# A change to a kernel

A Trainium2 kernel in raw Bass. Each change is traced through the code before it is run; then its result is given, and at the end why.

## The inputs

From the reference program:

~~~python
D_MODEL = 1024
BATCH = 1
SEQ = 512
DEPTH = 2
MLA_HEADS = 6
MLA_Q_RANK = 384
MLA_KV_RANK = 256
MLA_NOPE = 64
MLA_ROPE = 32
MLA_QK = MLA_NOPE + MLA_ROPE
MLA_V = 64
DIFF_HEADS = 4
DIFF_QK = 64
DIFF_V = 2 * DIFF_QK
GQA_HEADS = 6
GQA_KV_HEADS = 2
GQA_GROUP = GQA_HEADS // GQA_KV_HEADS
GQA_DIM = 64
GRID_W = 64
Q_BLOCK = 128
ROPE_THETA = 10000.0
EPS = 1e-6
FFN_HIDDEN = -(-(8 * D_MODEL) // (3 * 256)) * 256
IN_SIZES = [
    MLA_Q_RANK, MLA_KV_RANK, MLA_ROPE,
    DIFF_HEADS * 2 * DIFF_QK, DIFF_HEADS * 2 * DIFF_QK, DIFF_HEADS * DIFF_V,
    GQA_HEADS * GQA_DIM, GQA_KV_HEADS * GQA_DIM, GQA_KV_HEADS * GQA_DIM,
]
IN_WIDTH = sum(IN_SIZES)
IN_OFFSETS = [int(v) for v in np.cumsum(IN_SIZES)[:-1]]
MIX_WIDTH = MLA_HEADS * MLA_V + DIFF_HEADS * DIFF_V + GQA_HEADS * GQA_DIM
DEPTH_2 = 1
CTX_LEN = 256
CHUNK = 64
GLA_HEADS = 4
GLA_DK = D_MODEL // 2
GLA_DV = D_MODEL
GLA_DK_HEAD = GLA_DK // GLA_HEADS
GLA_DV_HEAD = GLA_DV // GLA_HEADS
GLA_RANK = 16
def setup_inputs(seed=0):
    out = dict(first_inputs(seed))
    for name, value in second_inputs(seed + 1).items():
        if name != "x":
            out[name + "_2"] = value
    return out
def setup_inputs(seed=0):
    import zlib
    import numpy as np
    out = dict(_drawn_inputs(seed))
    spreads = {}
    factors = {'mla_q_norm': 8.0,
     'mla_kv_norm': 5.486,
     'mla_q_gain': 8.0,
     'mla_k_gain': 8.0,
     'gqa_q_gain': 8.0,
     'gqa_k_gain': 8.0,
     'mlstm_conv_w_2': 7.554,
     'mlstm_conv_b_2': 8.0,
     'mlstm_norm_g_2': 3.428}
    for name, (base, spread) in spreads.items():
        noise = np.random.default_rng([zlib.crc32(name.encode()), seed]).standard_normal(out[name].shape)
        drawn = base * np.exp(spread * noise) if base else spread * noise
        out[name] = jnp.asarray(drawn.astype(out[name].dtype))
    for name, factor in factors.items():
        out[name] = (out[name] * factor).astype(out[name].dtype)
    return out
~~~

## The kernel

This version passes the check below. Parts that the changes do not touch are left out, as marked.

~~~python
import numpy as np
from itertools import chain
from contextlib import ExitStack
import concourse.bass as bass
from concourse import mybir
F32 = mybir.dt.float32
ALU = mybir.AluOpType
ACT = mybir.ActivationFunctionType
AX = mybir.AxisListType
D, S, L, P = 1024, 512, 2, 128
KT, TT = D // P, S // P
EPS = 1e-6
# ... lines 13 to 21 left out
NH2, DK, DV = 4, 128, 256
# ... lines 23 to 31 left out
class Program:
    def __init__(self, engine, chain=None):
        self.e, self.chain, self.seen = engine, chain, {}
    def more(self, sem, k=1):
        self.seen[sem] = self.seen.get(sem, 0) + k
        self.e.wait_ge(sem, self.seen[sem])
    def do(self, ins, sem=None):
        sem = sem or self.chain
        ins.then_inc(sem, 1)
        self.more(sem)
    def also(self, sem):
        self.e.sem_inc(sem, 1)
    def release(self, sem):
        self.also(sem)
# ... lines 46 to 54 left out
    def take(self, engine):
        self.n += 1
        engine.wait_ge(self.filled, self.n)
        return self.banks[(self.n - 1) % len(self.banks)]
def build(nc, A, out):
    ctx = ExitStack()
    with ctx:
        def sb(name, shape, dt=F32):
            return ctx.enter_context(nc.sbuf_tensor(name, shape, dt))
        def sem(name):
            return ctx.enter_context(nc.semaphore(name))
        xT = sb("xT", [P, KT, S])
        C = sb("C", [P, 2944])
        ident = sb("ident", [P, P])
        ones = sb("ones", [P, P])
# ... lines 70 to 82 left out
        bada = sb("bada", [P, 48])
        vec2 = sb("vec2", [P, 5, KT])
# ... lines 85 to 91 stand in the diff
        ssg = sb("ssg", [P, TT])
        rsg = sb("rsg", [P, TT])
# ... lines 94 to 113 left out
            R = mixing.enter_context(nc.sbuf_tensor("R", [P, 26624], F32))
# ... lines 115 to 175 left out
        N_DIFF, N_PAIR = BH * TT, (BH + GH // 2 + AH // 2) * TT
# ... lines 177 to 202 left out
        Y = R[:, 0:4096].rearrange("p (a c) -> p a c", a=KT)
        YM = R[:, 4096:8192].rearrange("p (a c) -> p a c", a=KT)
        HB = 512 + SEQ2 + 6 * 257 + 1024
        def head(h):
            o = 8192 + (h % 2) * HB
            return (R[:, o:o + 512], R[:, o + 512:o + 1280],
                    R[:, o + 1280:o + 2822].rearrange("p (a c) -> p a c", a=6),
                    R[:, o + 2822:o + 3846].rearrange("p (a c) -> p a c", a=2))
# ... lines 211 to 215 left out
        ST = R[:, g_at:g_at + 12 * 257].rearrange("p (a c) -> p a c", a=12)
# ... lines 217 to 223 left out
        W1 = R[:, 5888:5888 + 768]
        W2 = R[:, 6656:6656 + 768]
# ... lines 226 to 228 left out
        kdt = R[:, 7424:8192].rearrange("p (a c) -> p a c", a=6)
# ... lines 230 to 249 left out
        rWI = [r[:, 512:1024] for r in rows_]
# ... lines 251 to 261 stand in the diff
              R[0:NH2, m_rows + 2304:m_rows + 3072]]
# ... lines 263 to 265 left out
        LR_AT, GATES_AT = 15884, 26136
# ... lines 267 to 296 left out
        a_full, a_free = sem("a_full"), sem("a_free")
        d_full, d_free = sem("d_full"), sem("d_free")
        act_step, dve_step, pool_step = sem("act_step"), sem("dve_step"), sem("pool_step")
        setup = sem("setup")
# ... lines 301 to 306 stand in the diff
        sums_full, spread_full, inv_copied = sem("sums_full"), sem("spread_full"), sem("inv_copied")
# ... lines 308 to 342 left out
        z_ready, min_ready, ln_ready, b_ready, b2_ready = sem("z_ready"), sem("min_ready"), sem("ln_ready"), sem("b_ready"), sem("b2_ready")
# ... lines 344 to 349 stand in the diff
        emc_ready, u_permuted = sem("emc_ready"), sem("u_permuted")
# ... lines 351 to 365 left out
        before = []
# ... lines 367 to 374 left out
        W_IN = (quarter_pieces("diff_qk", c1, 2 * BH * BV)
# ... lines 376 to 407 left out
        SECOND = ([(name, h) for h in range(NH2) for name in ("qk", "v", "gate")]
                  + [("v", NH2), ("gate", NH2), ("qk", NH2)]
                  + [(name, h) for h in range(NH2 + 1, 2 * NH2) for name in ("qk", "v", "gate")])
        N_PROJ = len(SECOND)
        SECOND += [("branch", m) for m in range(KT)] + [("out", j) for j in range(4)]
        PLACE = [j % 2 for j in range(N_PROJ)] + [(0, 2, 3)[j % 3] for j in range(KT + 4)]
        def place_parts(i, raw_at=None, n=256):
            if i < 2:
                return slot(i, KT, n), *piece_parts(i, n)
            at_ = LATE_AT + (i - 2) * SLOT
            a, b = [slice(o, o + KT * n) for o in (at_, at_ + SLOT // 2)]
            return [t.rearrange("p (k c) -> p k c", k=KT) for t in (R[:, a], R_parts[:, b], R_parts[:, a])]
# ... lines 420 to 422 left out
        def second_dmas(j):
            (name, h), w = SECOND[j], A["w_in_2"][0]
            dst = place_parts(PLACE[j])[0]
            if name == "branch":
                return [(dst[:, :, n * P:(n + 1) * P], cols(w, O_BR + n * D + h * P, O_BR + n * D + (h + 1) * P)) for n in range(2)]
            if name == "out":
                return [(dst, cols(A["w_out_2"][0], h * 256, (h + 1) * 256))]
            o, h = (O_GLA, O_ML)[h // NH2], h % NH2
            if name == "qk":
                return [(dst[:, :, n * DK:(n + 1) * DK], cols(w, o[n] + h * DK, o[n] + (h + 1) * DK)) for n in range(2)]
            n = 2 if name == "v" else 3
            return [(dst, cols(w, o[n] + h * DV, o[n] + (h + 1) * DV))]
# ... lines 435 to 437 left out
        PROJECTIONS = [("q", 0), ("k", 1), ("k", 0)] + [("v", t) for t in range(6)] + [("gate", 0), ("gate", 1)]
# ... lines 439 to 481 left out
        def gla_order(d):
            return list(range(12)) if d == 0 else [3, 2, 1, 0] + list(range(11, 3, -1))
        def mlstm_order(d):
            return list(range(6)) if d == 0 else [1, 0] + list(range(5, 1, -1))
# ... lines 486 to 492 stand in the diff
                pg.do(e.tensor_copy(part, scratch))
# ... lines 494 to 502 left out
        def _(pool):
            pg = Program(pool, pool_step)
            n = 0
            def small(dst, src):
                nonlocal n
                pool.dma_start(dst, src, allow_slow_non_contiguous=True).then_inc(const_in, 16)
                n += 1
# ... lines 510 to 530 left out
            def vector(dst, src):
                nonlocal n2
                pool.dma_start(dst, src, allow_slow_non_contiguous=True).then_inc(vec_in, 16)
                n2 += 1
# ... lines 535 to 539 left out
            def more_vectors():
                vector(bada[:, :], by_feature(A["b_ada_2"][0]))
                for j, nm in enumerate(["norm1_g_2", "norm2_g_2", "final_g_2", "gla_norm_g_2", "mlstm_norm_g_2"]):
                    vector(vec2[:, j, :], by_feature(A[nm] if nm == "final_g_2" else A[nm][0]))
                for j in range(3):
                    vector(convw[:, j, :], by_feature(A["mlstm_conv_w_2"][0, j]))
# ... lines 546 to 552 stand in the diff
                high, low = piece_parts(i, n_)
                pg.more(piece_high)
                pg.do(nc.gpsimd.tensor_tensor(low, slot(i, KT, n_), high.bitcast(F32), ALU.subtract), piece_low)
# ... lines 556 to 589 left out
            between = [tables, lambda: head_gains(0), lambda: head_gains(1), vectors, lambda: feature_gains(1)]
# ... lines 591 to 615 left out
            pool.dma_start(tribias, A["c_tribias"]).then_inc(tab_in, 16)
            pool.dma_start(tri, A["c_tri"]).then_inc(tab_in, 16)
            pool.dma_start(pick, A["c_pick"]).then_inc(tab_in, 16)
            pg.do(nc.gpsimd.memset(wup, 0.0))
            for d in range(2):
                pool.dma_start(wup[d * RANK:(d + 1) * RANK, d, :], A["gla_w_up_2"][0, d]).then_inc(tab_in, 16)
            landed = [0] * 4
            def split_piece(j):
                i = PLACE[j]
                landed[i] += 16 * len(second_dmas(j))
# ... lines 626 to 632 stand in the diff
                pg.do(nc.gpsimd.tensor_copy(high, raw_))
                pg.do(nc.gpsimd.tensor_tensor(low, raw_, high.bitcast(F32), ALU.subtract), done)
# ... lines 635 to 650 stand in the diff
            fold_squares()
# ... lines 652 to 654 left out
        def _(pe):
            pp = Program(pe)
# ... lines 657 to 672 left out
            def run(steps):
                for _ in steps:
                    pass
# ... lines 676 to 702 left out
            def spread_roots(n):
                bank = db.fill(pe)
                pp.more(diag_ready)
                mm(bank[:, 0:n], ones[:, :], dg[:, 0:n], True, True).then_inc(d_full, 1)
# ... lines 707 to 718 left out
            def modulation(a):
# ... lines 720 to 722 left out
                mm(SP[1][:, 1, 0:1], ada_half(a)[:, 0:P], ones[:, 0:1], True, True).then_inc(ada_full, 1)
# ... lines 724 to 742 left out
            def attend(l):
                done = l * len(ITEMS)
                first = l * N_PAIR
                pt0, v0, ot0 = l * banks_filled(N_PAIR), l * N_DIFF, l * (N_PAIR - N_DIFF) // TT
                released = {id(D_BANKS[0]): (qk_ready, done + 3), id(D_BANKS[1]): (qk_ready, done + 4)}
                def beside(p_):
                    for item in BESIDE.get(p_, ()):
                        n = ITEMS.index(item)
                        if item == "gk":
                            pe.wait_ge(gT_ready, (l + 1) * TT)
                        if item == "mq0":
                            pe.wait_ge(aT_ready, (l + 1) * TT)
                        bank = id(ITEM_BANK[n])
                        part_transposes(l, item, released[bank])
                        released[bank] = (qk_ready, done + n + 1)
# ... lines 758 to 839 left out
            def layer(l):
# ... lines 841 to 843 left out
                for what, a, n in W_IN:
                    i = weights()
                    pp.more(piece_low)
                    high, low = piece_parts(i, n)
# ... lines 848 to 876 left out
                    if what == "latent" and n % P:
                        square_sum(0, 3, lambda k: QK[:, k, :], csq_ready, PTb[:, 0, :])
                        square_sum(3, 5, lambda k: QK[:, k, :], csq_ready, PTb[:, 1, :])
                        pe.wait_ge(a_free, rope_taken)
# ... lines 881 to 921 left out
            def ffn(l):
                before.append(len(read_by))
                if l < L:
                    pe.wait_ge(a_free, ab.n)
# ... lines 926 to 943 left out
                for q in range(NF):
# ... lines 945 to 951 left out
                    if q < FT:
                        for n, b_ in ((0, ab), (1, db)):
# ... lines 954 to 959 left out
                            if l < L and q == 0:
                                if n == 0:
                                    stream_sums(l)
                                else:
                                    pp.more(diag_ready)
                                    mm(NB[:, :], ones[:, :], dg[:, :], True, True).then_inc(spread_full, 1)
# ... lines 966 to 990 left out
            pe.wait_ge(a_free, ab.n)
            ab.banks = A_BANKS_2
            piece = 0
            XP = lambda k: (x_high(k), u_low(k))
            XcP = lambda k: (ctx_high_part(k), ctx_low_part(k))
            def job(ring_, o, pairs):
                bank = ring_.fill(pe)
                group(ring_, o(bank), pairs).then_inc(ring_.filled, 1)
# ... lines 999 to 1006 left out
            def parts_job(ring_, o, a, b, on_tile=None):
                bank = ring_.fill(pe)
                for ins in parts_steps(o(bank), a, b, on_tile):
                    pass
                ins.then_inc(ring_.filled, 1)
            def small(at_, n):
                _, high, low = small_parts(at_, n)
                return lambda k: (high[:, k, :], low[:, k, :])
            def piece_columns(j, a, n):
                _, high, low = place_parts(PLACE[j])
# ... lines 1017 to 1019 left out
            for kp in range(4):
                bank = ab.fill(pe)
                for k in range(2):
                    for t in range(CT):
                        ins = nc.tensor.transpose(bank[:, k * 256 + t * P:k * 256 + (t + 1) * P],
                                                  ctxin[:, t, (2 * kp + k) * P:(2 * kp + k + 1) * P], ident[:, :])
                ins.then_inc(a_full, 1)
            pe.wait_ge(lr_split, 1)
            parts_job(ab, lambda b: b[0:32, :], small(LR_AT, 2 * RANK), XP, lambda: pp.more(xn_ready))
# ... lines 1029 to 1035 stand in the diff
                        o, a, b = bank[:, 0:DV], lambda k: [x[:, t * P:(t + 1) * P] for x in f_(k)], piece_columns(j, 0, DV)
                    else:
# ... lines 1038 to 1046 left out
            def some(steps, n):
                for _ in range(n):
                    next(steps, None)
            def no_projections(name, m=0):
                return iter(())
            def decay_inputs(h, d):
                job(ab, lambda b: b[:, 0:256], [(wup[:, d, h * DK:(h + 1) * DK], lrT[:, 0:256])])
                job(ab, lambda b: b[:, :], [(wup[:, d, h * DK:(h + 1) * DK], lrT[:, 256:768])])
            def key_transposes(src):
                for a, n in ((0, 4), (4, 2)):
                    bank = ab.fill(pe)
                    for t in range(n):
                        ins = nc.tensor.transpose(bank[:, t * P:(t + 1) * P], src[:, (a + t) * P:(a + t + 1) * P], ident[:, :])
# ... lines 1060 to 1065 stand in the diff
                    ins = mm(bank[:, j * P:(j + 1) * P], ki[:, d, j * P:(j + 1) * P], qd[:, d, j * P:(j + 1) * P], True, True)
# ... lines 1067 to 1083 stand in the diff
                    bank = db.fill(pe)
                    mm(bank[:, 0:DV], SC[:, d, j, :], v_[:, CT + j, 0:DV], True, False)
# ... lines 1086 to 1090 left out
            def head_outputs():
                pp.more(og_normed)
                for m in range(2):
                    bank = db.fill(pe)
                    for t in range(TT):
                        ins = nc.tensor.transpose(bank[:, t * P:(t + 1) * P], og[:, t, m * P:(m + 1) * P], ident[:, :])
                    ins.then_inc(d_full, 1)
            first = projections(0)
            for name, m in PROJECTIONS[:2]:
                run(first(name, m))
# ... lines 1101 to 1137 stand in the diff
            run(nxt("k", 1))
            pp.more(rows_exp, 2)
# ... lines 1140 to 1145 left out
            def mlstm_scan(h, d, nxt):
                q_, k_, v_, _ = head(h)
# ... lines 1148 to 1154 left out
                between = nxt("v", (1, 4)[d])
# ... lines 1156 to 1172 left out
                pe.wait_ge(a_free, transposed)
                between = nxt("v", 3) if d == 0 else nxt("gate", 0)
# ... lines 1175 to 1178 left out
                pp.more(st_ready)
                for j in range(TT):
                    s_ = mlstm_order(d).index(CT + j)
# ... lines 1182 to 1188 stand in the diff
                if h == 0:
                    pe.wait_ge(emc_ready, 1)
                else:
                    nxt = projections(NH2 + h + 1) if h + 1 < NH2 else no_projections
# ... lines 1193 to 1204 left out
            for m in range(KT):
# ... lines 1206 to 1210 left out
                job(db, lambda b: b[:, :], [(branch_raw(m, 1)[:, k, :], YM[:, k, :]) for k in range(KT)])
                branch_read.append((d_full, db.n))
# ... lines 1213 to 1219 stand in the diff
            ffn(L)
            spread_roots(S)
            pp.more(xn_ready, KT)
# ... lines 1223 to 1229 left out
        def _(sp):
            sp.dma_start(ident[:, :], A["c_ident"][:, :]).then_inc(x_in[0], 16)
            for a in range(2):
                half = slice(a * D // 2, (a + 1) * D // 2)
                sp.dma_start(xin[:, :, half], A["x"][0].rearrange("(t p) c -> p t c", p=P)[:, :, half]).then_inc(x_in[a], 16)
# ... lines 1235 to 1241 left out
            def load_ffn(l):
# ... lines 1243 to 1245 left out
                else:
                    sp.wait_ge(*read_second[max(j for j in range(len(SECOND)) if PLACE[j] == 0)])
                for q in range(NF):
# ... lines 1249 to 1262 left out
                    if ada_at(l, q) is not None:
# ... lines 1264 to 1266 left out
                        sp.dma_start(ada_half(a).rearrange("p (k c) -> p k c", k=KT),
                                     cols(A["w_ada_2"][0], ADA[a][0] * P, (ADA[a][0] + 1) * P)).then_inc(ada_in[a % 2], 16)
# ... lines 1269 to 1281 left out
            def load_second(j):
# ... lines 1283 to 1285 left out
                elif i >= 2:
                    sp.wait_ge(y_ready, 2 * NH2)
                last[i] = j
                for dst, src in second_dmas(j):
                    sp.dma_start(dst, src).then_inc(piece_in[i], 16)
            def load_branch(m):
                sp.wait_ge(*(branch_read[m - 2] if m >= 2 else read_second[N_PROJ - 1]))
                for n, w in enumerate((A["w_br_gla_2"], A["w_br_mlstm_2"])):
                    sp.dma_start(branch_raw(m, n), cols(w[0], m * P, (m + 1) * P)).then_inc(br_in[m % 2], 16)
            for t in range(CT):
                sp.wait_ge(ada_read, len(ADA) - 1 + t)
                sp.dma_start(ctxin[:, t, :], A["ctx_2"][0][t * P:(t + 1) * P, :]).then_inc(ctx_in, 16)
# ... lines 1298 to 1300 left out
            sp.dma_start(small_parts(LR_AT, 2 * RANK)[0], cols(A["w_in_2"][0], O_LR, O_LR + 2 * RANK)).then_inc(lr_in, 16)
            for j in range(1, N_PROJ + 1):
                load_second(j)
                if j == 3:
                    sp.dma_start(small_parts(GATES_AT, 16)[0], cols(A["w_in_2"][0], O_GATES, O_GATES + 16)).then_inc(gates_in, 16)
# ... lines 1306 to 1318 left out
        def _(act):
# ... lines 1320 to 1327 left out
            def split_next(l):
                j = next(pieces[l], None)
                if j is not None:
                    (i, landed), n = piece_landed(l, j), W_IN[j][2]
                    act.wait_ge(w_in[i], landed)
# ... lines 1333 to 1374 left out
            def copy_out(dst, src, sem=None):
                ap.do(f(dst, src, ACT.Copy), sem)
            def scaled_out(dst, src, t, sem=None):
                ap.do(f(dst, src, ACT.Copy, scale=rt[:, t:t + 1]), sem)
            def high(l, item):
# ... lines 1380 to 1383 left out
            def attend(l):
                first, pt0 = l * N_PAIR, l * banks_filled(N_PAIR)
# ... lines 1386 to 1590 left out
            def evacuate(h, *jobs):
                q_, k_, v_, g_ = head(h)
                mlstm = h >= NH2
                for name, m in jobs:
                    if h >= 2:
                        act.wait_ge(y_ready, h - 1)
                    bank = ab.take(act)
                    if name == "v":
                        copy_out(v_[:, m, 0:DV], bank[:, 0:DV], a_free)
                    elif name == "gate":
                        ap.do(f(g_[:, m, :], bank[:, :], ACT.Sigmoid if mlstm else ACT.Silu), a_free)
                        if m == 1 and not mlstm:
                            ap.also(head_in)
                    elif mlstm:
                        a_, n = (1, 512) if name == "q" else ((515, 256), (773, 512))[m]
                        copy_out(raw[:, a_:a_ + n], bank[:, 0:n], a_free)
                        if name == "k" and m == 1:
                            ap.also(raw_ready)
                    elif name == "q":
                        ap.do(f(q_, bank[:, :], ACT.Copy, scale=float(DK) ** -0.5), a_free)
# ... lines 1611 to 1617 stand in the diff
                    bank = ab.take(act)
                    ap.do(f(W1[:, a:a + n], bank[:, 0:n], ACT.Identity, bias=bdec[:, d, h:h + 1]), a_free)
# ... lines 1620 to 1631 stand in the diff
                for a, n in ((0, 4), (4, 2)):
                    bank = ab.take(act)
                    copy_out(dst[:, a:a + n, :], bank[:, 0:n * P].rearrange("p (a c) -> p a c", a=n), a_free)
            def head_norm(scratch):
                ap.more(og_ready)
                for t in range(TT):
                    ap.do(f(scratch, og[:, t, :], ACT.Square, accum_out=ssg[:, t:t + 1]))
                ap.do(f(rsg[:, :], ssg[:, :], ACT.Sqrt, bias=eps[:, :], scale=1.0 / DV), og_root)
# ... lines 1640 to 1672 stand in the diff
                ap.do(f(q_, q_, ACT.Silu))
                ap.do(f(k_, k_, ACT.Silu), mqk_ready)
            evacuate(NH2, ("k", 0), ("k", 1))
            for d in range(2):
                ap.more(rows_ready)
                ap.do(f(rWK[d], rWK[d], ACT.Exp))
                ap.do(f(rWI[d], rWI[d], ACT.Exp))
                ap.do(f(mrow[:, d, 3, :], mrow[:, d, 2, :], ACT.Exp))
# ... lines 1681 to 1694 stand in the diff
                        bank = ab.take(act)
# ... lines 1696 to 1707 stand in the diff
                bank = ab.take(act)
# ... lines 1709 to 1717 left out
        def _(dve):
# ... lines 1719 to 1765 left out
            def low(l, item):
# ... lines 1767 to 1770 left out
            def attend(l):
                first, pt0 = l * N_PAIR, l * banks_filled(N_PAIR)
# ... lines 1773 to 1811 left out
            def layer(l):
                if l == 0:
                    dve.wait_ge(fg_in[0], 64)
                    for k in range(KT):
# ... lines 1816 to 1819 left out
                        if k == 6:
                            n_ = W_IN[0][2]
                            high, low_ = piece_parts(0, n_)
# ... lines 1823 to 1927 left out
            def norm_into_parts(gain, shift, x_l, x_h, beside=None):
                inv = spread(beside=beside)
                def low(k):
# ... lines 1931 to 1946 left out
            def split(high, low, value, sem):
                vp.do(v.tensor_copy(high, value))
                vp.do(v.tensor_tensor(low, value, high.bitcast(F32), ALU.subtract), sem)
# ... lines 1950 to 1991 left out
            for k in range(0, KT, 2):
                two = slice(k, k + 2)
                vp.do(v.tensor_tensor(spare_parts[:, two, :], ctxT[:, two, :], UP[:, two, 0:256].bitcast(F32), ALU.subtract), xn_ready)
            vp.do(v.memset(SC, 0.0))
# ... lines 1996 to 2014 stand in the diff
                vp.do(v.tensor_tensor(ki[:, d, :], k_[:, 256:768], W5, ALU.mult))
                vp.more(ekd_ready)
                vp.do(v.tensor_tensor(kd[:, d, :], k_, W2, ALU.mult), qk_decayed)
            def states(order, st, width, scale):
                for s_, c in enumerate(order[:-1]):
                    bank = db.take(dve)
                    if s_ == 0:
                        vp.do(v.tensor_copy(st[:, 1, 0:width], bank[:, 0:width]), d_free)
                    else:
# ... lines 2024 to 2034 stand in the diff
                        vp.do(v.tensor_copy(og[:, t, :], bank[:, 0:DV]), d_free)
                    else:
# ... lines 2037 to 2043 stand in the diff
                    vp.do(v.tensor_scalar(og[:, t, :], og[:, t, :], rsg[:, t:t + 1], None, ALU.mult))
                vp.also(og_normed)
                for m in range(2):
                    bank = db.take(dve)
                    o, x, g = dst[:, 2 * h + m, :], bank[:, :], g_[:, m, :]
                    if dst is Y:
                        o = o.rearrange("p (c r) -> p r c", r=8)
# ... lines 2051 to 2073 stand in the diff
                vp.do(v.tensor_tensor_scan(b[:, r], seg[0:NH2, :], LF[:, d, r], 0.0, ALU.mult, ALU.add))
                end = 255 if d == 0 else 0
                vp.do(v.tensor_tensor_scan(m[:, 0:256][:, r], LF[:, d, 0:256][:, r], gi[:, 0:256][:, r], 0.0, ALU.add, ALU.max))
# ... lines 2077 to 2099 left out
            def convolve(h):
                q_, k_, v_, _ = head(h)
                vp.more(raw_ready)
                for dst, at_, n, c in ((q_, 0, 512, h), (k_[:, 0:256], 514, 256, NH2 + h), (k_[:, 256:768], 772, 512, NH2 + h)):
                    vp.do(v.tensor_scalar(dst, raw[:, at_ + 1:at_ + 1 + n], convw[:, 1, c:c + 1], convb[:, c:c + 1], ALU.mult, ALU.add))
                    vp.do(v.scalar_tensor_tensor(dst, raw[:, at_:at_ + n], convw[:, 0, c:c + 1], dst, ALU.mult, ALU.add))
# ... lines 2106 to 2116 stand in the diff
            def mlstm_outputs(h, d):
                q_, k_, _, _ = head(h)
                scale = float(DK) ** -0.5
# ... lines 2120 to 2131 left out
                vp.also(wexp_in)
                vp.more(wexp_ready)
# ... lines 2134 to 2139 stand in the diff
                    vp.do(v.tensor_scalar(den[:, :], bank[:, DV:DV + 1], emc[:, d, t, h:h + 1], None, ALU.max))
                    vp.do(v.scalar_tensor_tensor(den[:, :], bank[:, DV:DV + 1], -1.0, den[:, :], ALU.mult, ALU.max))
                    vp.do(v.reciprocal(den[:, :], den[:, :]))
                    if d == 0:
                        vp.do(v.tensor_scalar(og[:, t, :], bank[:, 0:DV], den[:, :], None, ALU.mult), d_free)
                    else:
# ... lines 2146 to 2155 stand in the diff
                    vp.more(gate_ready)
                    vp.do(v.tensor_tensor(PTb[:, n, :], Pb[:, n, :], bank[:, :], ALU.mult), d_free)
                    vp.also(gate_used)
# ... lines 2159 to 2171 left out
def constants():
# ... lines 2173 to 2189 left out
    bias = np.stack([np.where(fwd, 0, -1e30), np.where(bwd, 0, -1e30)], 1).astype(f)
# ... lines 2191 to 2216 left out
~~~

## The check

Each version is built for the chip and then run in the instruction-level simulator with its race detector on. The run must end, and the outputs must be finite and agree with the reference within bounds. A version can fail by a data race, a semaphore race, a deadlock, NaN or inf, wrong values, a read of memory that it has not written, or a refusal by the build. The simulator fills memory that was never written with NaN and refuses most reads of bytes that still belong to an earlier tile.

## Change 1, to the kernel above

~~~diff
--- before.py
+++ after.py
@@ -85,7 +85,7 @@
         convw = sb("convw", [P, 3, KT])
         convb = sb("convb", [P, KT])
         bdec = sb("bdec", [P, 2, NH2])
-        bgate = sb("bgate", [NH2, 4])
+        bgate = sb("bgate", [16, 1])
         mod = sb("mod", [P, 48, 2])
         gm = sb("gm", [P, 3, KT])
         dec = sb("dec", [P, 2, NC2])
@@ -251,11 +251,9 @@
         rWK = [r[:, 1024:1792] for r in rows_]
         rA = [C[0:NH2, 1536:2048], C[0:NH2, 2048:2560]]
         assert m_at <= 26496, m_at
-        so = 8192 + HB
-        G16 = R[0:16, so:so + 768]
+        G16, LF16 = R[0:16, 21016:21784], R[0:16, 23832:24600]
         GR = R[0:NH2, 4096:4096 + 3072].rearrange("p (a c) -> p a c", a=4)
-        LF = R[0:NH2, so + 768:so + 2304].rearrange("p (a c) -> p a c", a=2)
-        LT = R[0:NH2, so + 2304:so + 3840].rearrange("p (a c) -> p a c", a=2)
+        LF = GR[:, 1:4:2, :]
         rB = [ring_rows for ring_rows in (R[0:NH2, m_rows:m_rows + 768],
                                           R[0:NH2, m_rows + 768:m_rows + 1536])]
         rM = [R[0:NH2, m_rows + 1536:m_rows + 2304],
@@ -301,6 +299,7 @@
         piece_in = [sem(f"piece_in{i}") for i in range(4)]
         br_in = [sem("br_in0"), sem("br_in1")]
         lr_in, gates_in = sem("lr_in"), sem("gates_in")
+        second_high, branch_split = sem("second_high"), sem("branch_split")
         piece_split, lr_split, gates_split = sem("piece_split"), sem("lr_split"), sem("gates_split")
         ctx_root, ctx_inverse, ctx_split = sem("ctx_root"), sem("ctx_inverse"), sem("ctx_split")
         sq_ready, folded = sem("sq_ready"), sem("folded")
@@ -344,6 +343,7 @@
         ekd_ready, eq_ready, ek_ready, dec_ready = sem("ekd_ready"), sem("eq_ready"), sem("ek_ready"), sem("dec_ready")
         qk_decayed = sem("qk_decayed")
         sc_ready, st_ready = sem("sc_ready"), sem("st_ready")
+        gates_logged = sem("gates_logged")
         og_ready, og_root, og_normed, y_ready = sem("og_ready"), sem("og_root"), sem("og_normed"), sem("y_ready")
         head_in = sem("head_in")
         gr_ready, gr_abs, gr_min, gr_ln, rows_ready, rows_exp = [sem(n) for n in ("gr_ready", "gr_abs", "gr_min", "gr_ln", "rows_ready", "rows_exp")]
@@ -486,7 +486,7 @@
         ptile = R[:, g_at + 3840:g_at + 4352]
         assert g_at + 4352 <= 26496
         gla_squares, mlstm_squares = R[:, g_at + 3584:g_at + 3840], kdm[:, 0:DV]
-        POOL_TILES = 4
+        POOL_TILES = 5
         def permute(pg, e, k, scratch):
             for part in (x_high(k), u_low(k)):
                 pg.do(e.tensor_copy(scratch.rearrange("p (c r) -> p c r", r=8), part.bitcast(F32).rearrange("p (r c) -> p c r", c=64)))
@@ -546,7 +546,7 @@
                 vector(convb[:, :], by_feature(A["mlstm_conv_b_2"][0]))
                 for d in range(2):
                     vector(bdec[:, d, :], by_feature(A["gla_b_dec_2"][0, d]))
-                vector(bgate[:, :], A["mlstm_b_gate_2"][0].rearrange("g h -> h g"))
+                vector(bgate[:, :], A["mlstm_b_gate_2"][0].rearrange("g h -> (g h)").unsqueeze(1))
             def low_part(l, j):
                 n_ = W_IN[j][2]
                 i = piece_landed(l, j)[0]
@@ -626,7 +626,7 @@
                 pool.wait_ge(piece_in[i], landed[i])
                 raw_, high, low = place_parts(i)
                 pg.do(nc.gpsimd.tensor_copy(high, raw_))
-                pg.do(nc.gpsimd.tensor_tensor(low, raw_, high.bitcast(F32), ALU.subtract), piece_split)
+                pg.do(nc.gpsimd.tensor_tensor(low, raw_, high.bitcast(F32), ALU.subtract), branch_split)
             def split_small(came, at_, n_, done):
                 pool.wait_ge(came, 16)
                 raw_, high, low = small_parts(at_, n_)
@@ -635,16 +635,13 @@
             pool.wait_ge(wl_ready, L * NF)
             split_piece(0)
             split_small(lr_in, LR_AT, 2 * RANK, lr_split)
-            for j in range(1, 4):
-                split_piece(j)
             split_small(gates_in, GATES_AT, 16, gates_split)
-            for j in range(4, SECOND.index(("gate", NH2))):
-                split_piece(j)
             pool.wait_ge(head_in, NH2)
             for k in range(POOL_TILES):
                 permute(pg, nc.gpsimd, k, ptile)
             pg.also(u_permuted)
-            for j in range(SECOND.index(("gate", NH2)), len(SECOND)):
+            landed = [16 * sum(len(second_dmas(j)) for j in range(N_PROJ) if PLACE[j] == i) for i in range(4)]
+            for j in range(N_PROJ, len(SECOND)):
                 split_piece(j)
             pg.seen[sq_ready] = 2 * L * KT
             pg.seen[folded] = 2 * L * (KT - 2)
@@ -1029,7 +1026,10 @@
             def projections(h):
                 def steps(name, m=0):
                     j = SECOND.index(("qk" if name in "qk" else name, h))
-                    pe.wait_ge(piece_split, j + 1)
+                    if j == 0:
+                        pe.wait_ge(branch_split, 1)
+                    else:
+                        pe.wait_ge(piece_split, j)
                     bank = ab.fill(pe)
                     if name == "v":
                         f_, t = (XcP, m) if m < CT else (XP, m - CT)
@@ -1060,6 +1060,7 @@
                     ins.then_inc(a_full, 1)
             def gla_scan(h, d, nxt):
                 _, _, v_, _ = head(h)
+                last_head = h == NH2 - 1
                 pp.more(qk_decayed)
                 bank = db.fill(pe)
                 for j in range(TT):
@@ -1067,17 +1068,47 @@
                 ins.then_inc(d_full, 1)
                 key_transposes(kd[:, d, :])
                 transposed = ab.n
-                run(nxt("v", (2, 5)[d]))
+                if d == 0:
+                    decay_inputs(h, 1)
+                    if h > 0:
+                        head_outputs()
+                    run(nxt("v", 0) if last_head else nxt("q"))
+                    beside_states = nxt("v", 1) if last_head else nxt("k", 1)
+                elif last_head:
+                    pe.wait_ge(gates_split, 1)
+                    parts_job(ab, lambda b: b[0:16, 0:256], small(GATES_AT, 16), XcP)
+                    parts_job(ab, lambda b: b[0:16, :], small(GATES_AT, 16), XP)
+                    beside_states = nxt("gate", 0)
+                else:
+                    decay_inputs(h + 1, 0)
+                    run(nxt("v", 3))
+                    beside_states = chain(nxt("v", 4), nxt("v", 5))
                 pe.wait_ge(a_free, transposed)
-                between = nxt("v", 3) if d == 0 else nxt("gate", 0)
                 order = gla_order(d)[:-1]
                 for c in order:
                     b_, t = c % 2 * CH, c // 2
                     job(db, lambda b: b[:, 0:DV], [(kdt[b_:b_ + CH, t, :], v_[b_:b_ + CH, t, 0:DV])])
                     if order.index(c) % 2:
-                        some(between, 2)
-                if d == 0:
-                    run(nxt("v", 4))
+                        some(beside_states, 2)
+                run(beside_states)
+                if d == 0 and last_head:
+                    pp.more(u_permuted, 2)
+                    for m in range(2, 6):
+                        run(nxt("v", m))
+                elif d == 0:
+                    run(nxt("k", 0))
+                    for m in range(3):
+                        run(nxt("v", m))
+                elif last_head:
+                    run(nxt("gate", 1))
+                    pe.wait_ge(gates_logged, 1)
+                    for g in range(4):
+                        rows16 = (G16, LF16)[g % 2]
+                        job(ab, lambda b: b[0:NH2, 0:256], [(ident[0:16, 4 * g:4 * g + 4], rows16[:, 0:256])])
+                        job(ab, lambda b: b[0:NH2, :], [(ident[0:16, 4 * g:4 * g + 4], rows16[:, 256:768])])
+                else:
+                    run(nxt("gate", 0))
+                    run(nxt("gate", 1))
                 pp.more(sc_ready)
                 pp.more(st_ready)
                 for j in range(TT):
@@ -1101,37 +1132,20 @@
             pp.more(xn_ready, KT // 2)
             parts_job(ab, lambda b: b[0:32, 0:256], small(LR_AT, 2 * RANK), XcP)
             pe.wait_ge(tab_in, 80)
-            for name, m in PROJECTIONS[2:]:
+            ranked = ab.n
+            run(first("k", 0))
+            pe.wait_ge(a_free, ranked)
+            decay_inputs(0, 0)
+            for name, m in PROJECTIONS[3:]:
                 run(first(name, m))
-            pe.wait_ge(a_free, ab.n)
             for h in range(NH2):
                 nxt = projections(h + 1)
-                decay_inputs(h, 0)
-                if h + 1 < NH2:
-                    run(nxt("q"))
-                decay_inputs(h, 1)
-                if h + 1 < NH2:
-                    run(nxt("k", 0))
-                    run(nxt("k", 1))
-                else:
-                    pp.more(u_permuted, 2)
-                run(nxt("v", 0))
-                run(nxt("v", 1))
                 gla_scan(h, 0, nxt)
                 gla_scan(h, 1, nxt)
-                run(nxt("gate", 1))
-                head_outputs()
-            pe.wait_ge(gates_split, 1)
-            parts_job(ab, lambda b: b[0:16, 0:256], small(GATES_AT, 16), XcP)
-            parts_job(ab, lambda b: b[0:16, :], small(GATES_AT, 16), XP)
-            gates_out = ab.n
             run(nxt("q"))
-            pe.wait_ge(a_free, gates_out)
-            for g in range(4):
-                job(ab, lambda b: b[0:NH2, 0:256], [(ident[0:16, 4 * g:4 * g + 4], G16[:, 0:256])])
-                job(ab, lambda b: b[0:NH2, :], [(ident[0:16, 4 * g:4 * g + 4], G16[:, 256:768])])
             run(nxt("k", 0))
             run(nxt("k", 1))
+            head_outputs()
             nxt = projections(NH2 + 1)
             run(nxt("q"))
             run(nxt("k", 0))
@@ -1182,7 +1196,7 @@
                     job(db, lambda b: b[:, 0:DV + 1], [(SCm[:, j, :], v_[:, CT + j, :]), (qi[:, j * P:(j + 1) * P], STm[:, s_, :])])
             def branch_gates(m, n):
                 j = N_PROJ + m
-                pe.wait_ge(piece_split, j + 1)
+                pe.wait_ge(branch_split, m + 2)
                 parts_job(ab, lambda b: b[:, :], piece_columns(j, n * P, P), XP)
                 read_second[j] = (a_full, ab.n)
             for h in range(NH2):
@@ -1213,7 +1227,7 @@
             pp.more(br_ready, KT)
             for m in range(KT):
                 j = N_PROJ + KT + m // 2
-                pe.wait_ge(piece_split, j + 1)
+                pe.wait_ge(branch_split, KT + m // 2 + 2)
                 parts_job(db, lambda b: b[:, :], piece_columns(j, m % 2 * P, P), lambda k: (BR_HIGH[:, k, :], BR_LOW[:, k, :]))
                 read_second[j] = (d_full, db.n)
             read_by.append((d_full, db.n))
@@ -1611,7 +1625,16 @@
                     else:
                         a_, n = ((0, 256), (256, 512))[m]
                         copy_out(k_[:, a_:a_ + n], bank[:, 0:n], a_free)
-            def decay_exponents(h, d, beside=()):
+            landed = [0] * 4
+            landed[0] = 16 * len(second_dmas(0))
+            def second_part(name, h):
+                j = SECOND.index((name, h))
+                i = PLACE[j]
+                landed[i] += 16 * len(second_dmas(j))
+                act.wait_ge(piece_in[i], landed[i])
+                raw_, high, _ = place_parts(i)
+                ap.do(f(high, raw_, ACT.Copy), second_high)
+            def decay_logs(h, d):
                 if 2 * h + d:
                     act.wait_ge(qk_decayed, 2 * h + d)
                 for a, n in ((0, 256), (256, 512)):
@@ -1620,12 +1643,12 @@
                 ap.do(f(W2, W1, ACT.Abs), z_ready)
                 ap.do(f(W2, W2, ACT.Exp, scale=-1.0))
                 ap.do(f(W2, W2, ACT.Ln, bias=ones[:, 0:1]), ln_ready)
+            def decay_exponents(h, d):
                 ap.more(b_ready)
                 ap.do(f(W4, W3[:, 256:768], ACT.Exp, scale=1.0 / 16), eq_ready)
                 ap.do(f(W5, W3[:, 256:768], ACT.Exp, scale=-1.0 / 16), ek_ready)
                 last = W3.rearrange("p (c l) -> p c l", l=CH)[:, :, CH - 1 if d == 0 else 0]
                 ap.do(f(dec[:, d, :], last, ACT.Exp, scale=1.0 / 16), dec_ready)
-                evacuate(h + 1, *beside)
                 ap.more(b2_ready)
                 ap.do(f(W2, W1, ACT.Exp, scale=1.0 / 16), ekd_ready)
             def keys_by_token(dst):
@@ -1640,33 +1663,56 @@
             rank_rows(256, 512)
             evacuate(0, *PROJECTIONS[:2])
             rank_rows(0, 256)
-            evacuate(0, *PROJECTIONS[2:])
+            second_part("v", 0)
+            evacuate(0, ("k", 0))
+            decay_logs(0, 0)
+            decay_exponents(0, 0)
+            evacuate(0, *[("v", m) for m in range(4)])
+            second_part("gate", 0)
+            evacuate(0, ("v", 4), ("v", 5), ("gate", 0), ("gate", 1))
+            second_part("qk", 1)
             for h in range(NH2):
                 n_ = h + 1
-                decay_exponents(h, 0, [("q", 0)] if n_ < NH2 else ())
-                decay_exponents(h, 1, [("k", 0)] if n_ < NH2 else ())
+                if h > 0:
+                    head_norm(gla_squares)
+                keys_by_token(kdt)
+                decay_logs(h, 1)
+                second_part("v", n_)
                 if n_ < NH2:
-                    evacuate(n_, ("k", 1))
-                evacuate(n_, ("v", 0), ("v", 1))
+                    evacuate(n_, ("q", 0), ("k", 1), ("k", 0))
+                    decay_exponents(h, 1)
+                    evacuate(n_, ("v", 0), ("v", 1), ("v", 2))
+                else:
+                    evacuate(n_, ("v", 0), ("v", 1))
+                    decay_exponents(h, 1)
+                    second_part("gate", n_)
+                    evacuate(n_, *[("v", m) for m in range(2, 6)])
                 keys_by_token(kdt)
-                evacuate(n_, ("v", 2), ("v", 3), ("v", 4))
-                keys_by_token(kdt)
-                evacuate(n_, ("v", 5), ("gate", 0))
-                head_norm(gla_squares)
-                evacuate(n_, ("gate", 1))
-            act.wait_ge(y_ready, NH2)
-            bank = ab.take(act)
-            copy_out(G16[:, 0:256], bank[0:16, 0:256], a_free)
-            bank = ab.take(act)
-            copy_out(G16[:, 256:768], bank[0:16, :], a_free)
-            evacuate(NH2, ("q", 0))
+                if n_ < NH2:
+                    decay_logs(n_, 0)
+                    second_part("gate", n_)
+                    evacuate(n_, ("v", 3), ("v", 4), ("v", 5))
+                    decay_exponents(n_, 0)
+                    evacuate(n_, ("gate", 0), ("gate", 1))
+                    if n_ + 1 < NH2:
+                        second_part("qk", n_ + 1)
+            for a, n in ((0, 256), (256, 512)):
+                bank = ab.take(act)
+                ap.do(f(G16[:, a:a + n], bank[0:16, 0:n], ACT.Identity, bias=bgate[:, 0:1]), a_free)
+            ap.do(f(LF16, G16, ACT.Abs))
+            ap.do(f(LF16, LF16, ACT.Exp, scale=-1.0))
+            ap.do(f(LF16, LF16, ACT.Ln, bias=ones[0:16, 0:1]), gr_ln)
+            evacuate(NH2, ("gate", 0))
+            second_part("qk", NH2)
+            evacuate(NH2, ("gate", 1))
             for g in range(4):
                 for a, n in ((0, 256), (256, 512)):
                     bank = ab.take(act)
-                    ap.do(f(GR[:, g, a:a + n], bank[0:NH2, 0:n], ACT.Identity, bias=bgate[:, g:g + 1]), a_free)
-            ap.do(f(LT, GR[:, 1:4:2, :], ACT.Abs), gr_abs)
-            ap.do(f(LT, LT, ACT.Exp, scale=-1.0))
-            ap.do(f(LT, LT, ACT.Ln, bias=ones[0:NH2, 0:1]), gr_ln)
+                    copy_out(GR[:, g, a:a + n], bank[0:NH2, 0:n], a_free)
+            ap.also(gr_ready)
+            head_norm(gla_squares)
+            evacuate(NH2, ("q", 0))
+            second_part("qk", NH2 + 1)
             def activate(h):
                 q_, k_, _, _ = head(h)
                 ap.more(conv_ready)
@@ -1681,14 +1727,19 @@
                 ap.do(f(rM[d], rM[d], ACT.Exp, scale=-1.0), rows_exp)
                 if d == 0:
                     activate(0)
+                    second_part("v", NH2 + 1)
                     evacuate(NH2 + 1, ("q", 0), ("k", 0), ("k", 1))
             act.wait_ge(emc_ready, 1)
             for h in range(NH2):
                 def beside(*jobs):
                     if h + 1 < NH2:
                         evacuate(NH2 + h + 1, *jobs)
+                follows = h + 1 < NH2
                 if h > 0:
-                    beside(("q", 0), ("k", 0), ("k", 1))
+                    beside(("q", 0))
+                    if follows:
+                        second_part("v", NH2 + h + 1)
+                    beside(("k", 0), ("k", 1))
                 beside(("v", 0))
                 for d in range(2):
                     if d == 0:
@@ -1696,12 +1747,16 @@
                         ap.do(f(KQ, bank[:, :].rearrange("p (a c) -> p a c", a=TT), ACT.Copy, scale=float(DK) ** -0.5), a_free)
                         ap.also(kq_ready)
                     beside(("v", (1, 4)[d]))
+                    if d == 1 and follows:
+                        second_part("gate", NH2 + h + 1)
                     ap.more(wexp_in)
                     ap.do(f(Wm, Wm, ACT.Exp), wexp_ready)
                     keys_by_token(kdtm)
                     beside(*((("v", 2), ("v", 3)), (("v", 5), ("gate", 0)))[d])
                 head_norm(mlstm_squares)
                 beside(("gate", 1))
+                if h + 2 < NH2:
+                    second_part("qk", NH2 + h + 2)
                 if h + 1 < NH2:
                     activate(h + 1)
             for n in range(2 * KT):
@@ -1996,19 +2051,21 @@
             dve.wait_ge(tab_in, 80)
             vp.do(v.memset(seg[:, :], 1.0))
             vp.do(v.memset(seg[:, 0:SEQ2:CH], 0.0))
-            def decays(h, d):
-                q_, k_, _, _ = head(h)
-                if d == 0:
-                    vp.more(head_in)
-                vp.more(z_ready)
-                vp.do(v.tensor_scalar(W1, W1, 0.0, None, ALU.min))
+            def second_low(name, h):
+                j = SECOND.index((name, h))
+                raw_, high, low = place_parts(PLACE[j])
+                dve.wait_ge(second_high, j)
+                vp.do(v.tensor_tensor(low, raw_, high.bitcast(F32), ALU.subtract), piece_split)
+            def decay_sums(h, d):
                 vp.more(ln_ready)
-                vp.do(v.tensor_tensor(W1, W1, W2, ALU.subtract))
+                vp.do(v.scalar_tensor_tensor(W1, W1, 0.0, W2, ALU.min, ALU.subtract))
                 r = slice(None, None, 1 if d == 0 else -1)
                 vp.do(v.tensor_tensor_scan(W3[:, r], seg[:, :], W1[:, r], 0.0, ALU.mult, ALU.add), b_ready)
                 b = W3.rearrange("p (c l) -> p c l", l=CH)
                 last = b[:, :, CH - 1 if d == 0 else 0]
                 vp.do(v.tensor_tensor(W1.rearrange("p (c l) -> p c l", l=CH), bc(last, CH, 2), b, ALU.subtract), b2_ready)
+            def decayed(h, d):
+                q_, k_, _, _ = head(h)
                 vp.more(eq_ready)
                 vp.do(v.tensor_tensor(qd[:, d, :], q_, W4, ALU.mult))
                 vp.more(ek_ready)
@@ -2024,11 +2081,11 @@
                         vp.do(v.scalar_tensor_tensor(st[:, s_ + 1, 0:width], st[:, s_, 0:width], scale(c), bank[:, 0:width],
                                                      ALU.mult, ALU.add), d_free)
                 vp.also(st_ready)
-            def gla_outputs(h, d):
+            def masked(d):
                 bank = db.take(dve)
                 vp.do(v.copy_predicated(SC[:, d], bc(tri[:, d, :], TT, 1), bank[:, :].rearrange("p (a c) -> p a c", a=TT)), d_free)
                 vp.also(sc_ready)
-                states(gla_order(d), ST, DV, lambda c: dec[:, d, c:c + 1])
+            def gla_outputs(d):
                 for t in range(TT):
                     bank = db.take(dve)
                     if d == 0:
@@ -2037,7 +2094,6 @@
                         vp.do(v.tensor_tensor(og[:, t, :], og[:, t, :], bank[:, 0:DV], ALU.add), d_free)
             def head_outputs(h, j, dst):
                 g_ = head(h)[3]
-                vp.also(og_ready)
                 vp.more(og_root)
                 vp.do(v.reciprocal(rsg[:, :], rsg[:, :]))
                 for t in range(TT):
@@ -2051,23 +2107,46 @@
                         x, g = [a.rearrange("p (r c) -> p r c", c=64) for a in (x, g)]
                     vp.do(v.scalar_tensor_tensor(o, x, vec2[:, j, 2 * h + m:2 * h + m + 1], g, ALU.mult, ALU.mult), d_free)
                 vp.also(y_ready)
+            second_low("v", 0)
+            decay_sums(0, 0)
+            decayed(0, 0)
+            second_low("gate", 0)
+            second_low("qk", 1)
             for h in range(NH2):
-                decays(h, 0)
+                vp.more(dec_ready)
+                masked(0)
+                if h > 0:
+                    head_outputs(h - 1, 3, Y)
+                second_low("v", h + 1)
                 if h == NH2 - 1:
+                    dve.wait_ge(head_in, NH2)
                     for k in range(POOL_TILES, KT):
                         permute(vp, v, k, og_row)
                     vp.also(u_permuted)
-                decays(h, 1)
-                for d in range(2):
-                    vp.more(dec_ready)
-                    gla_outputs(h, d)
-                head_outputs(h, 3, Y)
+                states(gla_order(0), ST, DV, lambda c: dec[:, 0, c:c + 1])
+                decay_sums(h, 1)
+                decayed(h, 1)
+                if h == NH2 - 1:
+                    second_low("gate", NH2)
+                gla_outputs(0)
+                vp.more(dec_ready)
+                masked(1)
+                states(gla_order(1), ST, DV, lambda c: dec[:, 1, c:c + 1])
+                if h + 1 < NH2:
+                    second_low("gate", h + 1)
+                    decay_sums(h + 1, 0)
+                    decayed(h + 1, 0)
+                    if h + 2 < NH2:
+                        second_low("qk", h + 2)
+                else:
+                    vp.more(gr_ln)
+                    vp.do(v.scalar_tensor_tensor(LF16, G16, 0.0, LF16, ALU.min, ALU.subtract), gates_logged)
+                    second_low("qk", NH2)
+                gla_outputs(1)
+                vp.also(og_ready)
             vp.do(v.memset(seg[:, :], 1.0))
             vp.do(v.memset(seg[:, 0:SEQ2:P], 0.0))
-            vp.more(gr_abs)
-            vp.do(v.tensor_scalar(LF, GR[:, 1:4:2, :], 0.0, None, ALU.min))
-            vp.more(gr_ln)
-            vp.do(v.tensor_tensor(LF, LF, LT, ALU.subtract))
+            vp.more(gr_ready)
             def rows(d):
                 gi, b, m = GR[:, 2 * d, :], rB[d], rM[d]
                 r = slice(None, None, 1 if d == 0 else -1)
@@ -2106,11 +2185,14 @@
                     last = v.scalar_tensor_tensor(dst, raw[:, at_ + 2:at_ + 2 + n], convw[:, 2, c:c + 1], dst, ALU.mult, ALU.add)
                     vp.do(last, conv_ready if at_ == 772 else None)
             rows(0)
+            head_outputs(NH2 - 1, 3, Y)
+            second_low("qk", NH2 + 1)
             for a in (0, 513, 514, 771, 772, 1285):
                 vp.do(v.memset(raw[:, a:a + 1], 0.0))
             vp.do(v.memset(head(0)[2][:, :, DV:DV + 1], 1.0))
             convolve(0)
             rows(1)
+            second_low("v", NH2 + 1)
             bank = db.take(dve)
             vp.do(v.tensor_copy(emc[:, :, :, :].rearrange("p a b c -> p (a b c)"), bank[:, 0:2 * TT * NH2]), d_free)
             vp.do(v.memset(head(1)[2][:, :, DV:DV + 1], 1.0), emc_ready)
@@ -2134,6 +2216,8 @@
                 if d == 0:
                     vp.more(kq_ready)
                 vp.do(v.tensor_tensor(SCm, Wm, KQ, ALU.mult), sc_ready)
+                if d == 1 and h + 1 < NH2:
+                    second_low("gate", NH2 + h + 1)
                 states(mlstm_order(d), STm, DV + 1, lambda c: dec[:, d, c:c + 1])
                 for t in range(TT):
                     bank = db.take(dve)
@@ -2146,10 +2230,15 @@
                         vp.do(v.scalar_tensor_tensor(og[:, t, :], bank[:, 0:DV], den[:, :], og[:, t, :], ALU.mult, ALU.add), d_free)
             for h in range(NH2):
                 if h + 1 < NH2:
+                    if h > 0:
+                        second_low("v", NH2 + h + 1)
                     convolve(h + 1)
                 for d in range(2):
                     mlstm_outputs(h, d)
+                vp.also(og_ready)
                 head_outputs(h, 4, YM)
+                if h + 2 < NH2:
+                    second_low("qk", NH2 + h + 2)
             for m in range(KT):
                 for n in range(2):
                     bank = db.take(dve)
~~~

### Trace

1. Hunks in order.
   - `bgate` becomes `[16, 1]`.
   - `G16` and `LF16` move to R 21016 and 23832; `LF` becomes odd rows of `GR`; `LT` and `so` go.
   - New semaphores: `second_high`, `branch_split`, `gates_logged`.
   - `POOL_TILES` goes from 4 to 5.
   - The `bgate` DMA is flattened to (g h).
   - Pool keeps pieces 0 and 24 onward, counted on `branch_split`; `landed` is recomputed.
   - PE: projection waits, `gla_scan` order, gate rows, `head_outputs`, branch waits.
   - ACT: `second_part`, split `decay_logs`/`decay_exponents`, new order.
   - DVE: `second_low`, `decay_sums`, `decayed`, `masked`, new order, `og_ready` moved to the callers.

2. Piece numbering. `SECOND` gives head h<4 the indices 3h, 3h+1, 3h+2; then v4=12, gate4=13, qk4=14, and heads 5, 6, 7 take 15 to 23. ACT calls `second_part` in the order v0, gate0, qk1 (1,2,3); v1, gate1, qk2 (4,5,6); 7,8,9; 10,11; 12,13; 14, 15, 16, 17; 18; 19,20,21; 22,23. DVE calls `second_low` as 1,2,3; 4,5,6; 7,8,9; 10,11; 12,13,14; 15,16; 17,18; 19,20,21; 22,23. Both rise by one, so `dve.wait_ge(second_high, j)` and `pe.wait_ge(piece_split, j)` name the right piece. PE uses `branch_split` 1 for j=0.

3. Branch counts. Pool gives 1 for piece 0 and m+2 for piece 24+m; PE waits `m + 2` and `KT + m // 2 + 2`. Rebinding `landed` in the pool function also changes what the closure `split_piece` sees. The new sum covers all j<24 per place, j=0 included, so the next wait is exact. ACT starts `landed[0]` with piece 0. Counts agree.

4. Does the ACT bank order match PE at the start? PE: lr, q, k1, lr, k0, two decay banks, v0..v5, gate0, gate1. ACT: rank rows, q, k1, rank rows, k0, two in `decay_logs(0, 0)`, v0..v3, v4, v5, gate0, gate1. They match. `decay_inputs(0, 0)` reads `lrT` after `pe.wait_ge(a_free, ranked)`, where `ranked` includes the second lr bank.

5. Head 0 in the loop. PE ab: two transposes of kd, two decay banks, q, k1, k0, v0, v1, v2; then two transposes, two decay banks of head 1, v3, v4, v5, gate0, gate1. ACT: `keys_by_token`, `decay_logs(0, 1)`, q, k1, k0, v0..v2, `keys_by_token`, `decay_logs(1, 0)`, v3..v5, gates. They match. On db, PE issues scores, 11 states, 4 outputs per direction; DVE takes masked, states, outputs in that order. `chain` and `some` fill ab banks lazily, but only db jobs come between them.

6. Middle head, h=2. PE puts `head_outputs()` between the d=0 scores and states; DVE calls `head_outputs(1, 3, Y)` after `masked(0)` and before `states`. Could PE sit in `pp.more(og_normed)` for ever? DVE needs `og_root`, ACT gives it in `head_norm` as its first act of that trip, after `og_ready` from DVE's previous trip. ACT next waits `y_ready` 2 before q of head 3, which that same `head_outputs` supplies. PE's q comes after `head_outputs`. No cycle.

7. Last head, h=3. PE ab: two transposes, two decay, v0, v1 (head 4), then v2..v5 after `pp.more(u_permuted, 2)`, two transposes, two G banks, gate0, gate1, eight row banks. ACT: keys, logs, v0, v1, exponents, v2..v5, keys, two G16 banks, gate0, gate1, eight copies. They match. v0 and v1 read only context, so they need no permuted x. The permutation waits `head_in` 4, given after the last GLA gate is evacuated in trip h=2; the remaining decay inputs read `lrT`. DVE's scratch `og_row` is used after `head_outputs(2)` and before `gla_outputs(0)`, so no live `og` is lost.

8. Cycle at the gates? PE waits `gates_logged`; DVE raises it after `states(gla_order(1))` and `gr_ln`. ACT raises `gr_ln` after the G16 banks, which PE issued before the states. Then DVE `second_low("qk", 4)` waits for `second_high` 14, which ACT gives after gate0; its load reuses place 0, whose tenant v4 was last read by v5 before. PE gate1 waits only piece 13. No cycle.

9. Reuse of decay buffers. `decay_logs` rewrites W1 only after `qk_decayed` reaches 2h+d, raised after DVE's last read of W2. DVE's W1 write follows `ln_ready`, so the Abs read is finished and dropping `z_ready` there is harmless. `dec[:, 0]` for head h+1 is written after `b_ready` of `decay_sums(h+1, 0)`, which DVE reaches after `states` of direction 0. `qd`, `ki`, `kd` of direction d are rewritten only after `gla_outputs(d)` took the banks of the last matmuls reading them; the Trainium skill's TensorE page states that matmuls complete in program order. `kdt` for the next direction is copied from transposes queued behind the matmuls that read the old one.

10. Does PE read v before it is written? The old `a_free` wait for all banks is gone. `pe.wait_ge(a_free, transposed)` covers banks filled earlier, and all six v banks of a head precede its first key transposes. It closes.

11. Gate rows. ACT adds `bgate[:, 0:1]` on 16 partitions; rows are (g h), and `ident[0:16, 4 * g:4 * g + 4]` picks four. Odd g take `LF16 = min(G16, 0) - ln(1 + exp(-|G16|))`, so `LF = GR[:, 1:4:2, :]` holds the logs for both directions. Operands start at partition 0, legal for ACT, DVE and PE. `GR` covers 4096 to 7168: W1 and W2 are dead by `gates_logged`, and kdt at 7424 is clear.

12. Placement of G16 and LF16. They are written while direction 1 of head 3 may still need `qd`, `ST`, `SC` and `og`. The bases `g_at`, `m_rows` and that of `og` are left out, so no overlap can be shown or excluded. Heads end at 8192 + 2·3846 = 15884, below 21016; LF16 ends at 24600, below `GATES_AT` 26136.

13. Removal of `act.wait_ge(y_ready, NH2)`. `raw` and `rows(0)` may now be written before `head_outputs(3)` finishes. `evacuate(4, …)` waits y_ready 3, enough for head(0), last used by head 2. Head 5 waits y_ready 4 for head(1). `rows(0)` now runs beside `head_norm(gla_squares)`; whether `m_rows` rows meet `g_at + 3584` stands in omitted lines. This stays a possible race, not a shown one.

14. mLSTM part. ACT q (head 4), qk5 split, k0, k1; PE q, k0, k1, `head_outputs`, then q of 5; DVE `rows(0)`, `head_outputs(3)`, `second_low` 15. Piece 16 needs place 0 free, after k1 of head 4, which ACT has evacuated. In the scans, gate5 (17) is split by ACT before `wexp_in` and by DVE before `states`, ahead of PE's gate0 between states. For head 6, ACT evacuates q, splits v6 and then evacuates k0, k1; DVE does `second_low` 19 before `convolve`, whose `raw_ready` comes after. No cycle. `og_ready` is still raised once per head.

15. Weighing. Counts, bank orders and buffer reuse all close in printed lines. The riskiest new access is ACT's `G16` and `LF16` write during the last GLA direction; PE's read of it is closed by `pe.wait_ge(gates_logged, 1)`, while its clearance from other R tenants, with that of `rows(0)`, rests on omitted offsets. The forecast is a pass, with a data race as the residual risk.

Verdict before the run: it passes the check (chance of passing: 74 in 100).

### Result

The version passed the check. It also gave the right result on a Trainium2 chip.

## Why change 1 passed

A near version deadlocked:

~~~text
DeadlockException: Deadlock detected!
simulate(): machine quiescent with 9 timeline(s) still parked — deadlock:
  Core 0: DVE waits for PE, PE waits for DVE.
  Core 0: DVE is stuck at I-24536 (TensorScalarPtr, kernel.py:2081): d_full (Sem110) is 232 and must be >= 233. PE I-12430 (Matmult, kernel.py:665) would add 1, but comes 7 instructions after I-12422, where PE is stuck; 149 more instructions would add to it.
  Core 0: PE is stuck at I-12422 (EventSemaphore, just before kernel.py:665): piece_split (Sem126) is 16 and must be >= 17. DVE I-24549 (TensorTensor, kernel.py:2058) would add 1, but comes 8 instructions after I-24536, where DVE is stuck; 6 more instructions would add to it.
[cut]
~~~

From that version to this one:

~~~diff
--- before.py
+++ after.py
@@ -2217,7 +2217,7 @@
                     vp.more(kq_ready)
                 vp.do(v.tensor_tensor(SCm, Wm, KQ, ALU.mult), sc_ready)
-                states(mlstm_order(d), STm, DV + 1, lambda c: dec[:, d, c:c + 1])
                 if d == 1 and h + 1 < NH2:
                     second_low("gate", NH2 + h + 1)
+                states(mlstm_order(d), STm, DV + 1, lambda c: dec[:, d, c:c + 1])
                 for t in range(TT):
                     bank = db.take(dve)
~~~

The place where the near version broke is the second direction of an mLSTM head. PE there sets `between = nxt("v", 3) if d == 0 else nxt("gate", 0)`, so PE must project the next head's gate while feeding `states`. For h = 0 that gate is head 5's, index 17 in `SECOND`, and PE executes `pe.wait_ge(piece_split, j)` with 17.

This version runs `second_low("gate", NH2 + h + 1)` before `states(...)`. Its own wait, `second_high` 17, is already met. ACT issues `second_part("gate", NH2 + h + 1)` before the `Wm` Exp that raises `wexp_ready`, and DVE has passed `vp.more(wexp_ready)`.

The near version had the two DVE calls the other way round. Its message shows DVE stuck in the `scalar_tensor_tensor` of `states`, with `d_full` at 232 and 233 needed. PE is stuck with `piece_split` at 16 and 17 needed. The increment DVE owed is I-24549, the subtraction in `second_low`, queued after I-24536. PE's matmul I-12430 came after its own wait. Each engine waited on work queued behind the other's wait. The rule comes from the code and the message: a wait cannot be met by an increment queued behind an instruction that depends on that wait.

The trace in hindsight. The forecast was right. Step 14 decided it: gate5 (17) is split "by DVE before `states`, ahead of PE's gate0 between states". The near run confirms that ordering.

Step 15 is false in "buffer reuse all close in printed lines": steps 12 and 13 left the clearance of `G16`, `LF16` and the `rows(0)` rows open, because the definitions of `g_at` and `m_rows` are left out. The bank orders of the mLSTM scans do not close in printed lines either, since most of `mlstm_scan` is left out. Step 15 also ranked the `G16` and `LF16` write as riskiest, while the near version broke at the order step 14 had closed.

Step 7's use of `og_row` as part of `og` also rests on a left-out definition. The pass with the race detector on settles those doubts for the simulator. The chip run shows a right result and does not by itself prove the absence of a race.

To carry over. When a producer step moves to an engine that also consumes the user's results, check that it is queued before the first consuming instruction whose input the other engine issues behind its wait for that step. Here the gate split on DVE before `states` meets that.
